# A change to a kernel

A Trainium2 kernel in raw Bass. Each change is traced through the code before it is run; then its result is given, and at the end why.

## The inputs

From the reference program:

~~~python
D_MODEL = 2048
BATCH = 1
SEQ = 256
DEPTH = 1
N_META = 16
BLOCK_Q = 128
ROPE_THETA = 500000.0
EPS = 1e-6
N_DIFF_HEADS = 8
DIFF_HEAD_DIM = 64
DIFF_V_DIM = 2 * DIFF_HEAD_DIM
DIFF_ROT_DIM = DIFF_HEAD_DIM // 4
N_FOX_HEADS = 8
FOX_HEAD_DIM = 128
N_BRANCH = 2
DIFF_QK_W = N_DIFF_HEADS * 2 * DIFF_HEAD_DIM
DIFF_V_W = N_DIFF_HEADS * DIFF_V_DIM
FOX_W = N_FOX_HEADS * FOX_HEAD_DIM
W_IN_SPLITS = (DIFF_QK_W, DIFF_QK_W, DIFF_V_W, FOX_W, FOX_W, FOX_W, N_FOX_HEADS, D_MODEL, D_MODEL)
W_IN_COLS = sum(W_IN_SPLITS)
PEER_HEADS = 8
PEER_N_KEYS = 128
PEER_N_EXPERTS = PEER_N_KEYS * PEER_N_KEYS
PEER_KEY_DIM = 128
PEER_HALF = PEER_KEY_DIM // 2
PEER_TOPK = 16
PEER_CHUNK = 128
kernel_name = 'hybrid_diff_fox_peer_meta'
_drawn_inputs = setup_inputs
def setup_inputs(seed: int = 0) -> dict:
    key = jax.random.key(seed)
    ks = jax.random.split(key, 24)
    f32 = jnp.float32
    nrm = lambda k, shape, sc: jax.random.normal(k, shape, f32) * sc
    L_ = DEPTH
    return {
        'x': nrm(ks[0], (BATCH, SEQ, D_MODEL), 1.0),
        'meta_tokens': nrm(ks[1], (N_META, D_MODEL), 1.0),
        'norm_mix_g': 1.0 + nrm(ks[2], (L_, D_MODEL), 0.02),
        'w_in': nrm(ks[3], (L_, D_MODEL, W_IN_COLS), D_MODEL ** -0.5),
        'b_forget': 2.0 + nrm(ks[4], (L_, N_FOX_HEADS), 0.5),
        'b_gate': nrm(ks[5], (L_, N_BRANCH, D_MODEL), 0.02),
        'diff_q_norm_g': 1.0 + nrm(ks[6], (L_, DIFF_HEAD_DIM), 0.02),
        'diff_k_norm_g': 1.0 + nrm(ks[7], (L_, DIFF_HEAD_DIM), 0.02),
        'fox_q_norm_g': 1.0 + nrm(ks[8], (L_, FOX_HEAD_DIM), 0.02),
        'fox_k_norm_g': 1.0 + nrm(ks[9], (L_, FOX_HEAD_DIM), 0.02),
        'lambda_q1': nrm(ks[10], (L_, DIFF_HEAD_DIM), 0.1),
        'lambda_k1': nrm(ks[11], (L_, DIFF_HEAD_DIM), 0.1),
        'lambda_q2': nrm(ks[12], (L_, DIFF_HEAD_DIM), 0.1),
        'lambda_k2': nrm(ks[13], (L_, DIFF_HEAD_DIM), 0.1),
        'diff_subln_g': 1.0 + nrm(ks[14], (L_, DIFF_V_DIM), 0.02),
        'w_branch_diff': nrm(ks[15], (L_, DIFF_V_W, D_MODEL), DIFF_V_W ** -0.5),
        'w_branch_fox': nrm(ks[16], (L_, FOX_W, D_MODEL), FOX_W ** -0.5),
        'w_out': nrm(ks[17], (L_, D_MODEL, D_MODEL), D_MODEL ** -0.5),
        'norm_peer_g': 1.0 + nrm(ks[18], (L_, D_MODEL), 0.02),
        'peer_w_query': nrm(ks[19], (L_, D_MODEL, PEER_HEADS * PEER_KEY_DIM), D_MODEL ** -0.5),
        'peer_sub_keys': nrm(ks[20], (L_, PEER_HEADS, 2, PEER_N_KEYS, PEER_HALF), PEER_HALF ** -0.5),
        'peer_expert_u': nrm(ks[21], (L_, PEER_N_EXPERTS, D_MODEL), D_MODEL ** -0.5),
        'peer_expert_v': nrm(ks[22], (L_, PEER_N_EXPERTS, D_MODEL), PEER_HEADS ** -0.5),
    }
def setup_inputs(seed=0):
    import zlib
    import numpy as np
    out = dict(_drawn_inputs(seed))
    spreads = {}
    factors = {'b_gate': 5.61,
     'diff_q_norm_g': 3.004,
     'diff_k_norm_g': 3.153,
     'fox_q_norm_g': 17.527,
     'fox_k_norm_g': 18.597,
     'lambda_q1': 6.328,
     'diff_subln_g': 9.302,
     'norm_peer_g': 11.389}
    for name, (base, spread) in spreads.items():
        noise = np.random.default_rng([zlib.crc32(name.encode()), seed]).standard_normal(out[name].shape)
        drawn = base * np.exp(spread * noise) if base else spread * noise
        out[name] = __import__('jax').numpy.asarray(drawn.astype(out[name].dtype))
    for name, factor in factors.items():
        out[name] = (out[name] * factor).astype(out[name].dtype)
    return out
~~~

## The kernel

This version passes the check below. Parts that the changes do not touch are left out, as marked.

~~~python
import numpy as np
from contextlib import ExitStack
import concourse.bass as bass
from concourse import mybir
F32 = mybir.dt.float32
F32R = mybir.dt.float32r
U32 = mybir.dt.uint32
BF16 = mybir.dt.bfloat16
ACT = mybir.ActivationFunctionType
ALU = mybir.AluOpType
AX = mybir.AxisListType
ds = bass.ds
P = 128
D = 2048
KC = D // P
# ... lines 16 to 20 left out
NK = 128
# ... lines 22 to 109 left out
        self.eng, self.sem, self.base, self.n = eng, sem, 0, 0
# ... lines 111 to 132 left out
def hybrid_layer(nc, stream, u_cols, u_rows, v_rows, x_t, params, consts, h1_rows, gates_at, cum_at, out):
    with ExitStack() as ctx:
        def sb(name, cols, dt=F32):
            return ctx.enter_context(nc.sbuf_tensor(name, [P, cols], dt))
        def sem(name):
            return ctx.enter_context(nc.semaphore(name))
        with nc.sbuf_tensor("squares", [P, SQUARES], F32R) as squares:
            pass
        arena = sb("arena", NK * T)
# ... lines 142 to 146 left out
        psum = ctx.enter_context(nc.psum_tensor("psum", [P, 8 * 512], F32))
        def bank(b, a=0, w=512):
            return psum[:, b * 512 + a:b * 512 + a + w]
        class Region:
            def __init__(self, a, b):
                self.a, self.b, self.first = a, b, a
            def take(self, w):
# ... lines 154 to 156 left out
                return arena[:, a:a + w]
# ... lines 158 to 220 left out
        rows = r_o.again().take(2 * D)
# ... lines 222 to 259 left out
        got = [top.take(D) for _ in range(RING)]
        acc = got[2]
        x_rows = psum[:, 4 * 512:4 * 512 + D]
        x_twice = h1T[:, 0:KC // 2, :].rearrange("p k t -> p (k t)").rearrange("p (k r t) -> p k r t", r=2, t=TS)
        slots = [raw[:, 0:D], raw[:, D:2 * D], top.take(D)]
# ... lines 265 to 268 left out
        W = arena[:, 0:NK * TD].rearrange("p (c t) -> p c t", c=NK)
# ... lines 270 to 282 left out
        last_hi, last_lo = (xr[:, n * KC * T + 512:n * KC * T + 512 + D] for n in range(2))
# ... lines 284 to 311 left out
        h1_low, h1_high, res, low_rows = arena[:, D:2 * D], arena[:, 2 * D:3 * D], got[0], got[1]
# ... lines 313 to 318 left out
        landed = [sem(f"half_landed{s}") for s in range(4)]
        hi_done, lo_done, half_done = sem("hi_done"), sem("lo_done"), sem("half_multiplied")
        bank_free, upper_done = sem("bank_free"), sem("upper_products")
        low_copied, low_added = sem("x_lo_half_copied"), sem("x_lo_half_added")
        loaded, x_loaded = sem("constants_loaded"), [sem(f"x_loaded{n}") for n in range(4)]
        first_loaded, params_loaded, sums_done = sem("first_constants_loaded"), sem("params_loaded"), sem("sums_done")
        wf_split, wf_rest = sem("forget_weights_hi"), sem("forget_weights_lo")
        sq_done, ms_done, std_done = sem("squares_done"), sem("mean_square_done"), sem("std_done")
        g_loaded, squared, gates_scaled, forget_low = (
            sem("norm_weights_loaded"), sem("head_squares"), sem("gates_scaled"), sem("forget_low_rows"))
        blank_set = sem("blank_columns_set")
        squares_low, means_exact, o_squared = sem("squares_low"), sem("means_exact"), sem("head_out_squares")
        h2_weighted, h1_summed = sem("h2_weighted"), sem("h1_squares_summed")
        normed, split_hi, split_lo = sem("normed"), sem("x_hi_done"), sem("x_lo_done")
        forget_ps, forget_z, forget_e = sem("forget_logits"), sem("forget_z"), sem("forget_ln")
        forget_abs, cum_done, cum_stored, cum_moved, lam_dots, lam_exp = (
            sem("forget_abs"), sem("cum_done"), sem("cum_stored"), sem("cum_moved"), sem("lambda_dots"),
            sem("lambda_exp"))
        dve_s, act_s = sem("vector_chain"), sem("scalar_chain")
        head_ms, head_std, head_normed = sem("head_mean_square"), sem("head_std"), sem("head_normed")
        rot_done, roped = sem("rope_swapped"), sem("roped")
        mask_keys, mask_ready, scored, masked, exped = sem("fox_mask_keys"), sem("fox_mask_ready"), sem("scored"), sem("masked"), sem("exponentials")
        prob_ready, vt_done, v_ready = sem("probabilities"), sem("v_transposed"), sem("v_ready")
        pt_done, pt_ready, pv_done, o_ready = sem("p_transposed"), sem("p_ready"), sem("pv_done"), sem("heads_out")
        sig_done, key_scores, scores_sb = sem("sigmoids"), sem("head_key_scores"), sem("head_scores_in_sbuf")
        rows_ps, rows_act, rows_out = sem("h1_rows_psum"), sem("h1_rows_in_sbuf"), sem("h1_rows_stored")
        sc_ready, sc_taken, best_ready, best_exp = (
            sem("head_scores_ready"), sem("head_scores_taken"), sem("head_best_ready"), sem("head_best_exp"))
        padding_set = sem("padding_set")
        zero_set, zeroed, picked = sem("zeros_set"), sem("gates_zeroed"), [sem(f"picks_ready{b}") for b in range(2)]
        moved = [sem(f"picks_moved{n}") for n in range(2)]
        x_rows_ps, x_doubled = sem("sparse_rows_psum"), sem("sparse_tokens_doubled")
        row_in, row_used = [sem(f"expert_rows_in{n}") for n in range(RING)], sem("expert_rows_used")
        low_part = sem("x_lo_products")
        dots_act, acc_zero = sem("sparse_gelu"), sem("accumulator_zeroed")
        acc_in, acc_moved, sparse_out, low_sb, low_products = (
            sem("accumulator_in"), sem("accumulator_moved"), sem("sparse_rows_summed"), sem("low_rows_in_sbuf"),
            sem("low_rows_multiplied"))
        res_sb, last_products = sem("high_rows_in_sbuf"), sem("last_products")
        low_bank_idle, low_residual, residual_in = (
            sem("low_banks_idle"), sem("low_residual_in_psum"), sem("residual_in_psum"))
        scattered = [sem(f"gates_scattered{b}") for b in range(2)]
        first_gates = [sem(f"first_gates_in{n}") for n in range(2)]
        gates_in, scaled = [sem(f"gates_in{n}") for n in range(2)], sem("weights_gated")
        o_ms, o_std_done, heads_normed = sem("head_out_mean_square"), sem("head_out_std"), sem("head_out_normed")
        w_hi, w_lo = sem("expert_weight_hi"), sem("expert_weight_lo")
        rows_back = [sem(f"h1_rows_back{n}") for n in range(2)]
        out_sb, stored = sem("out_in_sbuf"), sem("stored")
        block = ctx.enter_context(nc.Block())
        def hi_half(act, base, k):
            s = k % 4
            act.wait_ge(landed[s], base * 4 + 16 * (k // 4 + 1))
            nc.scalar.activation(whi[:, s * HALF:(s + 1) * HALF], raw[:, s * HALF:(s + 1) * HALF],
                                 ACT.Copy).then_inc(hi_done, 1)
        def lo_half(dve, base, k):
            s = k % 4
            dve.wait_ge(hi_done, base + k + 1)
            nc.vector.tensor_tensor(wlo[:, k % 2 * HALF:(k % 2 + 1) * HALF], raw[:, s * HALF:(s + 1) * HALF],
                                    f(whi[:, s * HALF:(s + 1) * HALF]), ALU.subtract).then_inc(lo_done, 1)
        def hi_block(act, b):
            act.wait_ge(block_landed[b % 3], 16 * (b // 3 + (b % 3 == 2)))
            nc.scalar.activation(whi[:, b % 2 * D:(b % 2 + 1) * D], slots[b % 3], ACT.Copy).then_inc(hi_done, 2)
        def lo_part(dve, b, parts):
            if 0 in parts:
                dve.wait_ge(hi_done, 2 * F_U + 2 * b + 2)
                dve.wait_ge(half_done, 2 * F_U + 2 * b - 2)
            halves = [t.rearrange("p (z n) -> p z n", z=2) for t in (slots[b % 3], f(whi[:, b % 2 * D:(b % 2 + 1) * D]))]
            at = slice(parts[0], parts[-1] + 1)
            nc.vector.tensor_tensor(lows[b % 2][:, at], *(t[:, at] for t in halves), ALU.subtract).then_inc(lo_done, len(parts))
        B_LAST = B_U + B_V - 1
        def last_hi_half(act, z):
            act.wait_ge(block_landed[B_LAST % 3], 16 * (B_LAST // 3 + (B_LAST % 3 == 2)))
            nc.scalar.activation(last_hi[:, z * HALF:(z + 1) * HALF], slots[B_LAST % 3][:, z * HALF:(z + 1) * HALF],
                                 ACT.Copy).then_inc(hi_done, 1)
        def last_lo_half(dve, z):
            at = slice(z * HALF, (z + 1) * HALF)
            dve.wait_ge(hi_done, 2 * F_U + 2 * B_LAST + z + 1)
            nc.vector.tensor_tensor(last_lo[:, at], slots[B_LAST % 3][:, at], f(last_hi[:, at]), ALU.subtract).then_inc(lo_done, 1)
        @block.sync
        def _(sp):
            def load_x(n):
                sp.dma_start(xT[:, 4 * n:4 * n + 4, :].rearrange("p k t -> p (k t)"),
                             x_t[:, 4 * n * L:4 * (n + 1) * L]).then_inc(x_loaded[n], 16)
            def load(h, s):
                sp.dma_start(raw[:, s * HALF:(s + 1) * HALF], stream[ds(h, 1), :, :].rearrange("a p n -> (a p) n")
                             ).then_inc(landed[s], 16)
            sp.dma_start(p_sb[:, 0:KC], params[:, 0:KC]).then_inc(g_loaded, 16)
            load_x(0)
            load(0, 0)
            load_x(1)
            load(1, 1)
            load_x(2)
            load_x(3)
            load(2, 2)
            sp.dma_start(c_sb[:, 0:FIRST_CONSTS], consts[:, 0:FIRST_CONSTS]).then_inc(first_loaded, 16)
            load(3, 3)
            sp.dma_start(p_sb[:, KC:], params[:, KC:]).then_inc(params_loaded, 16)
            sp.dma_start(c_sb[:, FIRST_CONSTS:], consts[:, FIRST_CONSTS:]).then_inc(loaded, 16)
            with sp.Fori(0, F_U // 2 - 1) as i:
                for s in range(4):
                    sp.wait_ge(lo_done, i * 4 + (s + 1))
                    load(i * 4 + (4 + s), s)
            def load_block(b):
                sp.dma_start(slots[b % 3], u_blocks[b] if b < B_U else v_blocks[b - B_U]).then_inc(block_landed[b % 3], 16)
            def load_gates(p):
                sp.dma_start(gate_in[p % 2], gates_at[:, 2 * p:2 * p + 2, :].rearrange("p c t -> p (c t)")
                             ).then_inc(gates_in[p % 2], 16)
            def move_picks(h):
                sp.wait_ge(picked[1], h + 1)
                if h > 1:
                    sp.wait_ge(moved[h % 2], 64 * (h // 2))
                at = slice(h * NS, (h + 1) * NS)
                for dst, side in ((dense, 0), (sparse, 1)):
                    for j in range(2):
                        sp.dma_start(dst[j * TS:(j + 1) * TS, :, at],
                                     mixed[h][side * TS:(side + 1) * TS, :, j * NS:(j + 1) * NS]).then_inc(moved[h % 2], 16)
            for s in range(4):
                n = 2 * F_U - 4 + s
                sp.wait_ge(lo_done, n + 1)
                load(n + 4, s)
                if s == 2:
                    move_picks(0)
            sp.wait_ge(x_rows_ps, 1)
            load_block(2)
            for n in range(B_U + B_V - 3):
                sp.wait_ge(lo_done, 2 * F_U + 2 * n + 2)
                load_block(n + 3)
                for h in range(HEADS):
                    if h and n == (route_at(2 * h, STEPS - 1) + 6) // 2:
                        move_picks(h)
                c = n - B_U
                if c == 1:
                    sp.wait_ge(row_used, ROWS)
                    sp.dma_start(acc[TS:P, :], h1_rows[TS:P, D:2 * D]).then_inc(acc_in, 16)
                if c % 2 == 0 and 0 <= c < B_V - 4:
                    sp.wait_ge(scaled, c + 2)
                    load_gates(c // 2 + 2)
            sp.dma_start(h1_low, h1_rows[:, 0:D]).then_inc(rows_back[0], 16)
            sp.wait_ge(sparse_out, 1)
            sp.dma_start(out[TD:T, :], res[TS:P, :]).then_inc(stored, 16)
            def store_bank(n):
                sp.wait_ge(out_sb, n + 1)
                sp.dma_start(out[0:P, n * 512:(n + 1) * 512], arena[:, n * 512:(n + 1) * 512]).then_inc(stored, 16)
            def store_low(j):
                half = slice(j * HALF, (j + 1) * HALF)
                sp.wait_ge(res_sb, j + 1)
                sp.dma_start(out[P:TD, half], res[0:TS, half]).then_inc(stored, 16)
            store_low(0)
            store_bank(0)
# ... lines 468 to 474 stand in the diff
            mm = nc.tensor.matmul
            def mul_half(base, k, acc, hi, lo, start, stop, split={}):
                s = k % 4
                pe.wait_ge(hi_done, base + k + 1)
                for c in range(8):
                    if c in split:
                        pe.wait_ge(split_lo, split[c])
                    w = whi[:, s * HALF + c * P:s * HALF + (c + 1) * P]
                    mm(acc, w, hi[c], start=start and c == 0, stop=False)
                    mm(acc, w, lo[c], start=False, stop=False)
                pe.wait_ge(lo_done, base + k + 1)
                s = k % 2
                for c in range(8):
                    last = mm(acc, wlo[:, s * HALF + c * P:s * HALF + (c + 1) * P], hi[c],
                              start=False, stop=stop and c == 7)
                last.then_inc(half_done, 1)
            def pair_half(base, k, b, both, hi, start, stop, split={}):
                s = k % 4
                pe.wait_ge(hi_done, base + k + 1)
                for c in range(8):
                    if c in split:
                        pe.wait_ge(split_lo, split[c])
                    mm(bank(b), whi[:, s * HALF + c * P:s * HALF + (c + 1) * P], both[c], start=start and c == 0, stop=False)
                pe.wait_ge(lo_done, base + k + 1)
                s = k % 2
                for c in range(8):
                    last = mm(bank(b, 0, T), wlo[:, s * HALF + c * P:s * HALF + (c + 1) * P], hi[c],
                              start=False, stop=stop and c == 7)
                last.then_inc(half_done, 1)
            def pair_block(base, k, b_free, b, both, hi):
                pe.wait_ge(bank_free, b_free)
                pair_half(base, k, b, both[0:8], hi[0:8], True, False)
                pair_half(base, k + 1, b, both[8:16], hi[8:16], False, True)
            def first_block():
                pe.wait_ge(bank_free, 1)
                for z in range(2):
                    pe.wait_ge(hi_done, z + 1)
                    for c in range(8):
                        k = 8 * z + c
                        pe.wait_ge(split_hi, k + 1)
                        mm(bank(0, 0, T), whi[:, z * HALF + c * P:z * HALF + (c + 1) * P], xhi[:, k, META:L], start=k == 0,
                           stop=False)
                    pe.wait_ge(lo_done, z + 1)
                    for c in range(8):
                        k = 8 * z + c
                        mm(bank(0, 0, T), wlo[:, z * HALF + c * P:z * HALF + (c + 1) * P], xhi[:, k, META:L], start=False,
# ... lines 521 to 526 left out
                    last.then_inc(half_done, 1)
# ... lines 528 to 612 left out
                        last = nc.tensor.transpose(psum[0:META, a:a + P], src[:, KEYS[0] + 2 * P:SC_W], C["ident"])
                        last.then_inc(pt_done, 1)
                    if p in (8, 9):
                        j = p - 8
                        pe.wait_ge(pt_ready, i * 2 + j + 1)
                        pe.wait_ge(o_ready, i * 2 + j + 1)
                        pe.wait_ge(v_ready, i * 2 + j + 1)
                        if j:
                            pe.wait_ge(squares_low, i * 3 + 3)
                            mean(bank(7, 0, T), "mean128", 0, T).then_inc(o_ms, 1)
                        mm(bank(2, j * T, T), v[j][:, 0:P], pT[j][:, 0:T], start=True, stop=False)
                        mm(bank(2, j * T + P - META, META + P), v[j][:, P:2 * P], pT[j][:, T:T + META + P],
                           start=False, stop=False)
                        mm(bank(2, j * T + T - META, META), v[j][:, 2 * P:3 * P], pT[j][:, T + META + P:PT_W],
                           start=False, stop=True).then_inc(pv_done, 1)
            head(0, True)
            with pe.Fori(1, HEADS) as i:
                head(i, False)
            def opening(base, free, hi, lo, pieces, banks, third=False):
                apart = banks[0] != banks[1]
                def piece_waits(ready, k):
                    at = k % 2 * 8
                    return {a - at: (ready, pieces + n + 1) for n, (a, _) in enumerate(PIECES) if at <= a < at + 8 and k < 2}
                def upper(k, a=0, b=8):
                    x, waits = hi[k % 2 * 8:k % 2 * 8 + 8], piece_waits(split_hi, k)
                    if a == 0:
                        if free is not None and k % 2 == 0:
                            pe.wait_ge(bank_free, free + k // 2 + 1)
                        pe.wait_ge(hi_done, base + k + 1)
                    for c in range(a, b):
                        if c in waits:
                            pe.wait_ge(*waits[c])
                        mm(bank(banks[k], 0, T), whi[:, k * HALF + c * P:k * HALF + (c + 1) * P], x[c],
                           start=(apart or k % 2 == 0) and c == 0, stop=False)
                def lower(k, a=0, b=8):
                    x = hi[k % 2 * 8:k % 2 * 8 + 8]
                    if a == 0:
                        pe.wait_ge(lo_done, base + k + 1)
                    for c in range(a, b):
                        last = mm(bank(banks[k], 0, T), wlo[:, k % 2 * HALF + c * P:k % 2 * HALF + (c + 1) * P], x[c],
                                  start=False, stop=(apart or k % 2 == 1) and c == 7)
                    return last
                def low_x(k):
                    x, waits = lo[k % 2 * 8:k % 2 * 8 + 8], piece_waits(split_lo, k)
                    for c in range(8):
                        if c in waits:
# ... lines 659 to 665 stand in the diff
                    upper(k, a, b)
                    last = lower(k, a, b)
                    if b == 8:
                        last.then_inc(upper_done, 1)
# ... lines 670 to 683 stand in the diff
                pe.wait_ge(bank_free, i * 2 + (F_BRANCH + q + 1))
                base = i * 4 + 2 * F_BRANCH
                pair_half(base, 2 * q, 2 + q % 2, both[0:8], hi[0:8], True, True)
                pair_half(base, 2 * q + 1, q % 2, both[8:16], hi[8:16], True, True)
            def keep_busy(n, b):
                for k in range(n):
                    mm(bank(b, 0, P), C["mean2048"], C["mean2048"], start=True, stop=True)
            keep_busy(6, 6)
            opening(2 * F_BRANCH, F_BRANCH, hi, lo, BRANCH_SPLITS, (2, 0, 3, 1))
            with pe.Fori(0, B_BRANCH // 2 - 1) as i:
                for q in range(2, 4):
                    branch_block(i, q)
            opening(2 * F_OUT, None, hi, lo, OUT_SPLITS, (4, 4, 5, 5))
            with pe.Fori(0, B_OUT // 2 - 1) as i:
                for q in range(2, 4):
                    pair_block(i * 4 + 2 * F_OUT, 2 * q, i * 2 + (F_OUT + q + 1), q + 2, both, hi)
            pe.wait_ge(h1_summed, 1)
            mm(bank(7, 0, T), C["mean2048"], h2_sq[:, 0, :], start=True, stop=False)
            for k in range(SUMMED, KC):
                pe.wait_ge(sq_done, 4 + k + 1)
                last = mm(bank(7, 0, T), C["mean2048"], h2_sq[:, k, :], start=False, stop=k == KC - 1)
            last.then_inc(ms_done, 1)
            def h1_to_rows(b, at, first, end):
                for k in range(first, end):
                    last = nc.tensor.transpose(bank(at, (k - first) * P, P), h1T[:, k, b * P:(b + 1) * P], C["ident"])
                last.then_inc(rows_ps, 1)
            pe.wait_ge(bank_free, 2 + F_QUERY)
            h1_to_rows(1, 0, KC // 2, KC)
            h1_to_rows(0, 2, 0, KC)
            pe.wait_ge(std_done, 2)
            h1_to_rows(1, 6, 0, KC // 2)
            pe.wait_ge(rows_act, 1)
            hi, both = [zhi[:, k] for k in range(KC)], [z_all[:, :, k] for k in range(KC)]
            lo = [zlo[:, k] for k in range(KC)]
            def head_scores(h):
                pe.wait_ge(bank_free, 2 + F_QUERY + h + 1)
                if h:
                    pe.wait_ge(scores_sb, h)
                for b in range(2):
                    for c in range(2):
                        r = slice(64 * c, 64 * c + 64)
                        last = mm(score_bank(h, c)[:, b * NK:(b + 1) * NK], qT[r, h, b * P:(b + 1) * P],
                                  C["sub_keys"][r, h * NK:(h + 1) * NK], start=True, stop=True)
                last.then_inc(key_scores, 1)
            keep_busy(2, 1)
            opening(2 * F_QUERY, F_QUERY, hi, lo, QUERY_SPLITS, (0, 0, 1, 1), True)
# ... lines 730 to 742 left out
            def expert_block(base, b, q):
                hi_w, at = whi[:, q % 2 * D:(q % 2 + 1) * D], U_BANKS[q]
# ... lines 745 to 756 left out
                last.then_inc(half_done, 2)
# ... lines 758 to 764 left out
            def value_block(base, c, first, idle=None, residual=None):
                q = c % 2
                hi_w = whi[:, q * D:(q + 1) * D]
# ... lines 768 to 804 left out
                for j in range(2):
                    part(0, j, psum, Whi[q][:, 0:P], True, False, True).then_inc(half_done, 1)
# ... lines 807 to 816 left out
            hi_w = [[t[:, n * 512:(n + 1) * 512] for n in range(4)] for t in (whi[:, 0:D], last_hi)]
# ... lines 818 to 837 left out
            for n in range(4):
# ... lines 839 to 843 left out
                last.then_inc(last_products, 1)
        @block.scalar
        def _(act):
# ... lines 847 to 866 left out
            act.wait_ge(half_done, 2)
            A(wf_hi, wf, ACT.Copy)
            A(wf_pad.rearrange("p k (r h) -> p k r h", h=HEADS), spread(wf.unsqueeze(2), 2, WF_LO // HEADS - 1),
              ACT.Copy).then_inc(wf_split, 1)
            act.wait_ge(first_loaded, 16)
            A(scal[:, 8:9], C["eps"], ACT.Sqrt)
            def token_factor():
                hi_half(act, 0, 4)
                act.wait_ge(loaded, 16)
                for name in exact:
                    last = A(exact[name], C[name], ACT.Copy)
# ... lines 878 to 882 left out
                A(fg[3][0:HEADS, :], psum[WF_LO:WF_W, 6 * 512:6 * 512 + L], ACT.Copy).then_inc(forget_low, 1)
# ... lines 884 to 892 left out
            def head(i, first):
                for p in range(PER_HEAD):
                    if p == 0 and not first:
                        hi_half(act, i * 20, 3)
                    if p == 9:
                        act.wait_ge(half_done, i * 20 + 2 * p + 1)
                        hi_half(act, i * 20, 2 * p + 4)
                        A(sm[:, 18:19], C["eps"], ACT.Sqrt)
                    if p == 4:
                        act.wait_ge(head_normed, i * 2 + 1)
                        for a, b in ((0, 32), (32, 0), (64, 96), (96, 64)):
                            last = A(rope_a[a:a + 32, :], qk[b:b + 32, 0:T + L], ACT.Copy)
                        last.then_inc(rot_done, 1)
                    act.wait_ge(half_done, i * 20 + 2 * p + 2)
                    if p in (0, 2):
                        at, n = QK_AT[names[p]]
                        A(qk_raw[:, at:at + n], bank(2, 0, T) if first and p == 0 else bank(p % 2, T, T), ACT.Copy
                          ).then_inc(low_copied, 1)
                    elif p > 5:
                        g = i * 4 + (p - 6)
                        A(gates[:, ds(g, 1), :].rearrange("p a t -> p (a t)"), bank(p % 2, T, T), ACT.Copy
# ... lines 914 to 943 left out
                    if p in (5, 6):
                        j, b = p - 5, (7, 5)[p - 5]
                        act.wait_ge(vt_done, i * 2 + j + 1)
                        A(v[j][0:META, 2 * P:3 * P], psum[0:META, b * 512 + 2 * P:b * 512 + 3 * P], ACT.Copy)
                        A(v[j][:, 0:2 * P], bank(b, 0, 2 * P), ACT.Copy).then_inc(v_ready, 1)
# ... lines 949 to 955 left out
                    if p in (8, 9):
# ... lines 957 to 961 left out
                        A(oT[:, ds(i, 1), j, :].rearrange("p a t -> p (a t)"), bank(2, j * T, T),
                          ACT.Copy).then_inc(o_ready, 1)
# ... lines 964 to 967 left out
            for a, b in PIECES:
                if a == HEADS:
                    act.wait_ge(heads_normed, HEADS)
                A(yhi[:, a:b, :], oT[:, a % HEADS:a % HEADS + b - a, 0 if a >= HEADS else 1, :],
                  ACT.Copy).then_inc(split_hi, 1)
# ... lines 973 to 978 left out
            def branch_low(i, m):
                q, j = m // 2, m % 2
                act.wait_ge(bank_free, i * 2 + (F_BRANCH + q + 2))
                A(br[j], bank(2 * (1 - j) + q, T, T), ACT.Copy).then_inc(low_copied, 1)
            def branch_hi(i, m):
                act.wait_ge(half_done, i * 4 + (2 * F_BRANCH + m + 1))
# ... lines 985 to 997 left out
            for a, b in PIECES:
                if a == HEADS // 2:
                    act.wait_ge(half_done, 2 * F_OUT)
                    branch_low(last, 3)
                act.wait_ge(bank_free, 2 + F_BRANCH + b)
                A(yhi[:, a:b, :], merged[:, a:b, :], ACT.Copy).then_inc(split_hi, 1)
            hi_half(act, last * 4 + 2 * F_BRANCH, 7)
            A(scal[:, 8:9], C["one"][:, 0:1], ACT.Sqrt)
            with act.Fori(0, B_OUT // 2) as i:
                for q in range(2):
                    for j in range(2):
                        act.wait_ge(half_done, i * 4 + (2 * F_OUT + 2 * q + j + 1))
# ... lines 1010 to 1017 left out
            A(rows[:, D + HALF:2 * D], bank(0, 0, HALF), ACT.Copy).then_inc(rows_act, 1)
            for a, b in PIECES:
                act.wait_ge(normed, b)
                A(zhi[:, a:b], h2[:, a:b, :].rearrange("p k (g t) -> p k g t", t=TS), ACT.Copy).then_inc(split_hi, 1)
            act.wait_ge(rows_ps, 3)
            A(rows[:, 0:D], bank(2, 0, D), ACT.Copy)
            A(rows[:, D:D + HALF], bank(6, 0, HALF), ACT.Copy).then_inc(rows_act, 1)
# ... lines 1025 to 1027 left out
            A(x_twice, spread(h2[:, :, TD:T].unsqueeze(2), 2, 2), ACT.Copy).then_inc(x_doubled, 1)
            def head_scores(h):
# ... lines 1030 to 1034 left out
                for c in range(2):
                    last = A(st[:, h, :, c, :], score_bank(h, c).rearrange("p (b n) -> p b n", b=2), ACT.Copy)
                last.then_inc(scores_sb, 1)
            def route_scores(t):
                act.wait_ge(scores_sb, t // 2 + 1)
                act.wait_ge(sc_taken, t + 1)
                A(sc, st[:, t // 2, 1 - t % 2, :, :], ACT.Copy).then_inc(sc_ready, 1)
            def route_gates(t):
                act.wait_ge(best_ready, t + 1)
                ch.link(A(neg_best, best[:, 0:1], ACT.Copy, scale=-1.0))
                A(gate_exp, best, ACT.Exp, bias=neg_best, accum_out=gate_sum[:, 0:1]).then_inc(best_exp, 1)
            for q in range(B_QUERY):
                act.wait_ge(half_done, 2 * F_QUERY + 2 * q + 2)
                A(qT[:, q, :], bank(q % 2, T, T), ACT.Copy).then_inc(low_copied, 1)
# ... lines 1049 to 1058 left out
            route_gates(1)
            route_scores(2)
            def one_weight(chunk):
                return W[:, ds(chunk, 1), :].rearrange("p a t -> p (a t)")
            act.wait_ge(zeroed, 16 * HEADS)
            def gelus(n):
                act.wait_ge(bank_free, F_U + n + 4)
                A(W[:, n:n + 2, :], W[:, n:n + 2, :], ACT.Gelu)
            def route_helps(n):
                for t in range(2, ROUTES):
                    if t > 2 and n == max(0, route_at(t, 0) // 2 - 2):
                        route_scores(t)
                    if n == route_at(t, 10) // 2 + 1:
                        route_gates(t)
            def weight_hi(chunk, q):
                act.wait_ge(scaled, chunk + 1)
                A(Whi[q], one_weight(chunk), ACT.Copy)
                A(Wagain[q], one_weight(chunk)[:, P:TD], ACT.Copy).then_inc(w_hi, 1)
            for n in range(B_U):
                if n == B_U - 1:
                    weight_hi(0, 0)
                act.wait_ge(half_done, 2 * F_U + 2 * n + 2)
                if n == 0:
                    head_scores(HEADS - 1)
                if n == B_U - 1:
                    act.wait_ge(scattered[0], 16 * TOPK * (HEADS - 2))
                A(one_weight(n), bank(U_BANKS[n % 4], TD, TD), ACT.Copy).then_inc(low_part, 1)
                hi_block(act, n + 2)
                if n and n % 2 == 0:
                    gelus(n - 2)
                route_helps(n)
                if n == B_U - 1:
                    gelus(n - 1)
            weight_hi(1, 1)
            for c in range(B_V - 2):
                act.wait_ge(half_done, 2 * F_V + 2 * c + 2)
                weight_hi(c + 2, c % 2)
                if c < B_V - 3:
                    hi_block(act, B_U + c + 2)
                if c >= B_V - 4:
                    last_hi_half(act, c - B_V + 4)
                if c == 0:
                    act.wait_ge(row_used, ROWS)
                    A(dots, dots, ACT.Gelu).then_inc(dots_act, 1)
            act.wait_ge(row_used, 2 * ROWS)
            for j in range(2):
# ... lines 1105 to 1115 stand in the diff
            nc.gpsimd.memset(zeros, 0.0).then_inc(zero_set, 1)
            pool.wait_ge(cum_done, 1)
            pool.dma_start(cum_at, fg[2][0:HEADS, :]).then_inc(cum_stored, 16)
            pool.wait_ge(cum_stored, 16)
            def load_keys(a, b):
                into = cum_at_work[:, a * L:b * L] if b <= KEYS_AT_WORK else r_low.again().take((b - a) * L)
                pool.dma_start(into, cum_at[a:b, :].rearrange("h t -> (h t)").unsqueeze(0)
                               .broadcast_to([P, (b - a) * L])).then_inc(cum_moved, 16)
            load_keys(0, 1)
            for n in range(2):
                pool.dma_start(cum_queries[:, n * HEADS:(n + 1) * HEADS],
                               cum_at[:, META + n * P:META + (n + 1) * P].rearrange("h q -> q h"),
                               allow_slow_non_contiguous=True).then_inc(cum_moved, 16)
            def mask_head(h):
                pool.wait_ge(masked, 3 * h)
                for n, keys in enumerate(KEYS):
                    at = slice(n * KEYS[0], n * KEYS[0] + keys)
                    nc.gpsimd.tensor_tensor(fox_mask[:, at], C["mask"][:, at], cum_keys[h][:, 0:keys],
                                            ALU.subtract).then_inc(mask_keys, 1)
                for n, keys in enumerate(KEYS):
                    at = slice(n * KEYS[0], n * KEYS[0] + keys)
                    pool.wait_ge(mask_keys, 2 * h + n + 1)
                    last = nc.gpsimd.tensor_scalar(fox_mask[:, at], fox_mask[:, at],
                                                   cum_queries[:, n * HEADS + h:n * HEADS + h + 1], None, ALU.add)
                last.then_inc(mask_ready, 1)
            pool.wait_ge(loaded, 16)
            pool.wait_ge(cum_moved, 48)
            mask_head(0)
            load_keys(1, KEYS_AT_WORK)
            load_keys(KEYS_AT_WORK, HEADS)
            pool.wait_ge(zero_set, 1)
            unset = gates_at.rearrange("p c t -> p (c t)")
            width = NK * TD // HEADS
            for h in range(HEADS):
                pool.wait_ge(o_ready, 2 * h + 1)
                pool.dma_start(unset[:, h * width:(h + 1) * width].rearrange("p (a n) -> p a n", n=P),
                               spread(zeros.unsqueeze(1), 1, width // P)).then_inc(zeroed, 16)
                if h:
                    pool.wait_ge(cum_moved, 80)
                    mask_head(h)
                for p in range(6, PER_HEAD):
                    g = gates[:, h * 4 + p - 6, :]
                    pool.wait_ge(bank_free, h * PER_HEAD + p + 3)
                    nc.gpsimd.tensor_tensor(g, g, factor_q, ALU.mult).then_inc(gates_scaled, 1)
            pool.wait_ge(zeroed, 16 * HEADS)
# ... lines 1161 to 1208 left out
            pool.dma_start(h1_high[0:TS, :], h1_rows[0:TS, D:2 * D]).then_inc(rows_back[1], 16)
        @block.vector
        def _(dve):
# ... lines 1212 to 1270 left out
            def head(i, first):
# ... lines 1272 to 1307 left out
                for p in range(PER_HEAD):
                    for j in range(2):
                        dve.wait_ge(half_done, i * 20 + 2 * p + j + 1)
# ... lines 1311 to 1420 left out
            def merge_product(i, q, j, first=False):
                dve.wait_ge(half_done, i * 4 + (2 * F_BRANCH + 2 * q + j + 1))
# ... lines 1423 to 1451 left out
            for n, (a, b) in enumerate(PIECES):
                if n == 1:
                    merge_product(last, 1, 1)
                    merge_sum(last, 1)
                    dve.wait_ge(half_done, 2 * F_OUT)
# ... lines 1457 to 1466 left out
            for k in range(KC):
                q = 4 + k % 2
                dve.wait_ge(half_done, 2 * F_OUT + 2 * k + 1)
                if k:
                    lo_half(dve, 2 * F_OUT, 2 * k + 2)
                dve.wait_ge(half_done, 2 * F_OUT + 2 * k + 2)
# ... lines 1473 to 1602 left out
            for k in range(2 * B_QUERY):
                dve.wait_ge(half_done, 2 * F_QUERY + k + 1)
# ... lines 1605 to 1622 left out
            def expert_sum(n):
                dve.wait_ge(half_done, 2 * F_U + 2 * n + 2)
                dve.wait_ge(low_part, n + 1)
                V.tensor_tensor(W[:, n, :], bank(U_BANKS[n % 4], 0, TD), W[:, n, :], ALU.add).then_inc(bank_free, 1)
            def expert_sums(n):
                dve.wait_ge(half_done, 2 * F_U + 2 * n + 4)
# ... lines 1629 to 1638 left out
                    lo_part(dve, n + 1, (0,))
                step(2 * n + 1)
                if n < B_U - 1:
                    lo_part(dve, n + 1, (1,))
                if n == B_U - 2:
                    gate_weights(0)
            weight_lo(0)
            expert_sum(B_U - 1)
            lo_part(dve, B_U, (0, 1))
            gate_weights(1)
            def bank_residual(n):
                dve.wait_ge(rows_back[0], 16)
                dve.wait_ge(half_done, 2 * F_V + 2 * (B_V - 3) + n // 2 + 1)
                V.tensor_tensor(bank(n), bank(n), h1_low[:, n * 512:(n + 1) * 512], ALU.add).then_inc(residual_in, 1)
            for c in range(B_V):
                n = B_U + c
                step(2 * n)
                if c < B_V - 2:
                    gate_weights(c + 2)
                step(2 * n + 1)
                if c == B_V - 2:
                    bank_residual(0)
                if c < B_V - 1:
                    weight_lo(c + 1)
                if c < B_V - 2:
                    lo_part(dve, n + 1, (0, 1))
                if c == B_V - 2:
                    for z in range(2):
                        last_lo_half(dve, z)
                if c in (B_V - 5, B_V - 4):
                    half = slice((c - B_V + 5) * HALF, (c - B_V + 6) * HALF)
                    rows_at = psum[0:TS, 2048 + half.start:2048 + half.stop]
                    dve.wait_ge(rows_back[1], 16)
                    dve.wait_ge(low_bank_idle, c - B_V + 6)
                    V.tensor_tensor(rows_at, rows_at, h1_high[0:TS, half], ALU.add).then_inc(low_residual, 1)
                if c == B_V - 6:
                    dve.wait_ge(acc_moved, 16)
                    V.tensor_tensor(res[TS:P, :], res[TS:P, :], acc[TS:P, :], ALU.add).then_inc(sparse_out, 1)
            def low_rows_out(j):
                half = slice(j * HALF, (j + 1) * HALF)
                dve.wait_ge(low_products, j + 1)
                dve.wait_ge(low_sb, j + 1)
                V.tensor_tensor(res[0:TS, half], psum[0:TS, 2048 + half.start:2048 + half.stop], low_rows[0:TS, half],
                                ALU.add).then_inc(res_sb, 1)
            bank_residual(1)
            low_rows_out(0)
            bank_residual(2)
            low_rows_out(1)
            bank_residual(3)
def lay_out(inputs):
    w_in = inputs["w_in"][0]
    n = HEADS * P
    cuts = np.cumsum([0, n, n, n, n, n, n, HEADS, D, D])
    dq, dk, dv, fq, fk, fv, wf, ga, gb = (w_in[:, a:b] for a, b in zip(cuts[:-1], cuts[1:]))
    gate_cols = np.concatenate([ga, gb], 1)
    half = np.r_[0:8, 16:40, 8:16, 40:64]
    turned = np.r_[half, 64 + half]
    dq, dk = (w.reshape(D, HEADS, P)[:, :, turned].reshape(D, n) for w in (dq, dk))
    order = []
    for h in range(HEADS):
        s = slice(h * P, (h + 1) * P)
        order += [dq[:, s], dk[:, s], fq[:, s], fk[:, s], dv[:, s], fv[:, s], gate_cols[:, h * 4 * P:(h + 1) * 4 * P]]
    branch = np.concatenate([inputs["w_branch_fox"][0], inputs["w_branch_diff"][0]], 0)
    cols = np.concatenate(order + [branch, inputs["w_out"][0], inputs["peer_w_query"][0]], 1)
    first = cols.reshape(KC, P, F_U, P).transpose(2, 1, 0, 3).reshape(F_U, P, D)
    u = inputs["peer_expert_u"][0].reshape(P, NK, KC, P).transpose(1, 3, 2, 0).reshape(B_U, P, D)
    u_rows, v_rows = (np.ascontiguousarray(inputs[n][0].reshape(P, NK, D).transpose(1, 0, 2).reshape(NK * P, D))
                      for n in ("peer_expert_u", "peer_expert_v"))
    stream = np.empty((F_U + 2, 2, P, HALF), np.float32)
    for at, part in ((0, first), (F_U, u[0:2])):
        stream[at:at + len(part)] = part.reshape(len(part), P, 2, HALF).transpose(0, 2, 1, 3)
    stream = stream.reshape(2 * F_U + 4, P, HALF)
    tokens = np.concatenate([inputs["meta_tokens"], inputs["x"][0]], 0)
    x_t = np.ascontiguousarray(tokens.T.reshape(KC, P, L).transpose(1, 0, 2).reshape(P, KC * L))
    at, width = columns(PARAMS)
    params = np.zeros((P, width), np.float32)
    def put(name, v):
        a, w = at[name]
        params[0:v.shape[0], a:a + w] = v
    put("g_mix", inputs["norm_mix_g"][0].reshape(KC, P).T)
    put("g_peer", inputs["norm_peer_g"][0].reshape(KC, P).T)
    put("b_gate", inputs["b_gate"][0].reshape(2 * KC, P).T)
    put("g_dq", np.tile(inputs["diff_q_norm_g"][0][half], 2)[:, None])
    put("g_dk", np.tile(inputs["diff_k_norm_g"][0][half], 2)[:, None])
    put("g_fq", inputs["fox_q_norm_g"][0][:, None])
    put("g_fk", inputs["fox_k_norm_g"][0][:, None])
    put("g_sub", inputs["diff_subln_g"][0][:, None])
    put("b_forget", inputs["b_forget"][0][:, None])
    lam = np.concatenate([inputs[n][0] for n in ("lambda_q1", "lambda_k1", "lambda_q2", "lambda_k2")])
    put("lambdas", np.broadcast_to(lam, (P, 256)))
    put("w_forget", wf.reshape(KC, P, HEADS).transpose(1, 0, 2).reshape(P, KC * HEADS))
    put("sub_keys", inputs["peer_sub_keys"][0].transpose(1, 3, 0, 2).reshape(P, HEADS * NK))
    return {"stream": stream, "u_cols": u.reshape(NK * P, D), "u_rows": u_rows, "v_rows": v_rows, "x_t": x_t, "params": params, "consts": shape_constants()}
def kernel(**inputs):
    import concourse.bacc as bacc
    from concourse.bass_utils import run_bass_kernel_spmd
    inputs = {k: np.asarray(v) for k, v in inputs.items()}
    arrays = lay_out(inputs)
    nc = bacc.Bacc("TRN2", target_bir_lowering=False, num_devices=1)
    aps = {n: nc.dram_tensor(n, a.shape, F32, kind="ExternalInput").ap() for n, a in arrays.items()}
    h1_rows = nc.dram_tensor("h1_rows", (P, 2 * D), F32, kind="Internal").ap()
    gates_at = nc.dram_tensor("gates", (P, NK, TD), F32, kind="Internal").ap()
    cum_at = nc.dram_tensor("cum_logf", (HEADS, L), F32, kind="Internal").ap()
    out = nc.dram_tensor("out", (T, D), F32, kind="ExternalOutput").ap()
    hybrid_layer(nc, aps["stream"], aps["u_cols"], aps["u_rows"], aps["v_rows"], aps["x_t"], aps["params"], aps["consts"], h1_rows, gates_at, cum_at, out)
    r = run_bass_kernel_spmd(nc, [arrays], core_ids=[0])
    return r.results[0]["out"].reshape(1, T, D)
~~~

## The check

Each version is built for the chip and then run in the instruction-level simulator with its race detector on. The run must end, and the outputs must be finite and agree with the reference within bounds. A version can fail by a data race, a semaphore race, a deadlock, NaN or inf, wrong values, a read of memory that it has not written, or a refusal by the build. The simulator fills memory that was never written with NaN and refuses most reads of bytes that still belong to an earlier tile. The race detector takes semaphore waits and drains, with what follows from them, as order. Queue order serves between TensorE's matmuls and transposes, except in the row-tile case below; on another engine it does not order a compute instruction's write after an earlier compute instruction's read, whatever the distance. It also counts as data races, when nothing orders them, two engines on one PSUM bank and 32-partition quadrant, reads included; two matmuls from different row tiles of one tiling mode into one bank and quadrant; and two Pool instructions in which different Q7 cores both read or both write the same 16 partitions, the cores being counted from each operand's start partition. A wait on an engine's compute instruction covers its earlier compute instructions. Most reads of SBUF or PSUM bytes last written under another tensor's name are refused, padding included.

## Change 1, to the kernel above

~~~diff
--- before.py
+++ after.py
@@ -468,7 +468,9 @@
             store_low(1)
             store_bank(1)
             store_bank(2)
-            sp.wait_ge(stored, 16 * 7)
+            sp.wait_ge(out_sb, 4)
+            sp.dma_start(out[0:P, 1536:1792], arena[:, 1536:1792]).then_inc(stored, 16)
+            sp.wait_ge(stored, 16 * 8)
             sp.wait_ge(rows_out, 16)
         @block.tensor
         def _(pe):
@@ -659,7 +661,7 @@
                             pe.wait_ge(*waits[c])
                         last = mm(bank(banks[k], T, T), whi[:, k * HALF + c * P:k * HALF + (c + 1) * P], x[c],
                                   start=(apart or k % 2 == 0) and c == 0, stop=(apart or k % 2 == 1) and c == 7)
-                    last.then_inc(half_done, 1)
+                    return last
                 for a, b in PIECES:
                     k = a // 8
                     a, b = a - 8 * k, b - 8 * k
@@ -670,14 +672,19 @@
                     if k == 0 or third:
                         upper(k + 2, a, b)
                 lower(2)
-                low_x(0)
+                low_x(0).then_inc(half_done, 1)
                 if not third:
                     upper(3)
                 if apart:
-                    low_x(1)
+                    low_x(1).then_inc(half_done, 1)
                 lower(3)
-                for k in range(2 if apart else 1, 4):
-                    low_x(k)
+                if third:
+                    low_x(2)
+                    low_x(1).then_inc(half_done, 2)
+                    low_x(3).then_inc(half_done, 1)
+                else:
+                    for k in range(2 if apart else 1, 4):
+                        low_x(k).then_inc(half_done, 1)
             hi, both = [yhi[:, k, :] for k in range(KC)], [y_both[:, k] for k in range(KC)]
             lo = [ylo[:, k, :] for k in range(KC)]
             def branch_block(i, q):
@@ -1105,11 +1112,14 @@
                 act.wait_ge(low_products, j + 1)
                 A(low_rows[0:TS, j * HALF:(j + 1) * HALF], psum[TS:P, 2048 + j * HALF:2048 + (j + 1) * HALF],
                   ACT.Copy).then_inc(low_sb, 1)
-            for n in range(4):
+            for n in range(3):
                 act.wait_ge(last_products, n + 1)
                 A(arena[:, n * 512:(n + 1) * 512], bank(n), ACT.Copy).then_inc(out_sb, 1)
-            act.wait_ge(out_sb, 4)
-            act.dma_start(out[0:P, 3 * 512:], arena[:, 3 * 512:4 * 512]).then_inc(stored, 16)
+            act.wait_ge(last_products, 4)
+            A(arena[:, 1536:1792], bank(3, 0, 256), ACT.Copy).then_inc(out_sb, 1)
+            A(arena[:, 1792:D], bank(3, 256, 256), ACT.Copy).then_inc(out_sb, 1)
+            act.wait_ge(out_sb, 5)
+            act.dma_start(out[0:P, 1792:D], arena[:, 1792:D]).then_inc(stored, 16)
         @block.gpsimd
         def _(pool):
             nc.gpsimd.memset(padded, 0.0).then_inc(padding_set, 1)
~~~

### Trace

1. The diff, in order.
 - Hunk 1 (sync): adds a wait `out_sb` 4 and a store of `arena[:, 1536:1792]` to `out[0:P, 1536:1792]`. The final `stored` wait goes from 16*7 to 16*8.
 - Hunk 2 (tensor): `low_x` returns `last` instead of incrementing `half_done`.
 - Hunk 3 (tensor): callers attach the increments. With `third`, the tail becomes `low_x(2)` (none), `low_x(1)` (+2), `low_x(3)` (+1). This touches PSUM banks 0 and 1, `whi` slots 0 to 3 and `half_done`.
 - Hunk 4 (scalar): the bank 3 copy is split into two 256-column copies with one `out_sb` increment each. ACT then waits `out_sb` 5 and stores columns 1792:2048.

2. Hunk 1, the count on `stored`. The increments are: `out[TD:T, :]` 1, `store_low(0)` and `store_low(1)` 2, `store_bank(0)`, `(1)`, `(2)` 3, the new SP store 1, the ACT store 1. That is 8 DMAs of 16 each, which is 128 and equals `16 * 8`. Several DMAs share this semaphore, which the Trainium skill's DMA page warns about for partial counts. The only printed wait is for the full total, so no partial count can meet it.

3. Hunk 1, the source bytes. Who writes `arena[:, 1536:1792]` before the SP store reads it? ACT increments `out_sb` at n = 0, 1, 2 (values 1, 2, 3), then at `A(arena[:, 1536:1792], bank(3, 0, 256), ...)` (value 4). Only ACT increments it in the printed lines. `sp.wait_ge(out_sb, 4)` is therefore met by the very copy that writes those columns. The next ACT copy writes 1792:2048, which is disjoint from what SP reads. The earlier waits `out_sb` n + 1 for n = 0, 1, 2 still match banks 0, 1, 2.

4. Hunk 4, the PSUM side. `bank(3, 0, 256)` is `psum[:, 1536:1792]` and `bank(3, 256, 256)` is `psum[:, 1792:2048]`, so together they cover bank 3 exactly once. Both come after `act.wait_ge(last_products, 4)`. Could PE or DVE still be on bank 3? The PE loop ends with `last.then_inc(last_products, 1)` on n = 3, its last product. `bank_residual(3)` on DVE writes bank 3, and its ordering against the last products lies in lines 818 to 843, left out. The first read of bank 3 occurs after the same wait as before, and the second ACT read is later still, so the split brings no access earlier. The operands are fp32 PSUM reads into SBUF, legal on ScalarE.

5. Hunk 4, the ACT store. `act.wait_ge(out_sb, 5)` is the completion of the second half copy, which wrote `arena[:, 1792:D]`. An instruction queue alone would not make a DMA see that write, and this wait does. The output columns 0:512, 512:1024, 1024:1536, 1536:1792 and 1792:2048 tile D = 2048 with no gap or overlap.

6. Hunk 2, callers of `low_x`. Is any call left without its increment? Non-third, apart (branch, banks 2, 0, 3, 1): `low_x(0).then_inc`, `low_x(1).then_inc`, then k = 2, 3, giving 4 increments in the old order. Non-third, not apart (out, banks 4, 4, 5, 5): k = 0, then 1, 2, 3, giving 4. Third (query, banks 0, 0, 1, 1): 1 + 2 + 1 = 4. `return last` stands at the level of `for c in range(8)`, so it returns the product for c = 7. Every later base count stays intact.

7. Hunk 3, accumulate flags. Low products write `bank(banks[k], T, T)` with start at `(apart or k % 2 == 0) and c == 0`. For query, `low_x(2)` starts in bank 1. By the PSUM page of the Trainium skill, a start clears the written bits of the whole bank over the quadrants touched, so an unfinished sum in `bank(1, 0, T)` would be lost. What writes `bank(1, 0, T)`? `upper(2)`, `upper(3)` (in the piece loop, since `third`), `lower(2)` and `lower(3)`. The order is `lower(2)`, `low_x(0)`, `lower(3)`, `low_x(2)`, so all four precede the start. Nothing adds to that half afterwards.

8. Does `low_x(1)`, now after `low_x(2)`, still accumulate? It writes `bank(0, T, T)` with start False. `low_x(0)` set those bits, and `low_x(2)` cleared only bank 1. `low_x(3)` adds to `bank(1, T, T)` with the bits that `low_x(2)` set. Each bank sees the same products in the same sequence as before.

9. Operands of the early `low_x(2)`. It reads `lo[0:8]` and `whi` slot 2. `piece_waits` gives waits only for `k < 2`, so `low_x(2)` has none of its own. Its `lo` pieces are those for which `low_x(0)` waited on `split_lo`, earlier on this same queue. Slot 2 was awaited by `upper(2)` with `hi_done` base + 3. `low_x(3)` reads `lo[8:16]`, and `low_x(1)` with the waits for that half still goes before it. Swapping 1 with 3 would have broken this, but the written order does not.

10. Early release through the merged increment. Values after base B = 2 * F_QUERY: `low_x(0)` B+1, `low_x(1)` B+3, `low_x(3)` B+4.
 - ACT at q = 0 waits `2 * F_QUERY + 2 * q + 2` = B+2, met only at B+3, when bank 0 holds both `low_x(0)` and `low_x(1)`. It reads `bank(0, T, T)` while PE works on bank 1, so there is no bank conflict.
 - At q = 1 it waits B+4, after `low_x(3)`, when bank 1 is complete.
 - DVE waits `2 * F_QUERY + k + 1`: k = 0 at B+1 as before, k = 1 and 2 both at B+3, k = 3 at B+4. The bodies in 1605 to 1622 are left out. A reader released at B+2 or B+3 finds halves 0, 1 and 2 all finished, because matmuls complete in program order.
 - Refilling `whi` slot 1 needs half 1 done, and slot 2 needs half 2 done; B+3 covers both. `wlo` reads ended with `lower(3)`, before B+3 in either order.
 - The middle trips (k = 4 and on) use `pair_block`, unchanged, starting from B+4.

11. Could holding back B+2 deadlock? Between B+1 and B+3 PE needs `lo_done` base + 4 for `lower(3)` and `split_lo` for `low_x(1)`. Both were also needed before B+2 in the old order. The inserted `low_x(2)` needs nothing new from DVE or ACT, so no cycle appears.

12. Is an increment of 2 from a matmul acceptable, and does it make a semaphore race? The expert block already has `last.then_inc(half_done, 2)` on PE. All increments come from one engine, whose matmuls complete in order, so a wait for B+2 has one instruction that can meet it.

13. Bank 1 before the opening: `h1_to_rows(1, 0, ...)` filled banks 0 and 1, ACT read them, and `pe.wait_ge(rows_act, 1)` closed that. `upper(2)` further waits on `bank_free`. No other printed reader touches bank 1 before B+4.

14. Weighing. No fault was found in either part. The riskiest new access is the early `low_x(2)`, whose start clears bank 1's bits; `lower(3)` standing directly before it closes that. Next is the SP store of half of bank 3's columns, closed by `sp.wait_ge(out_sb, 4)`. The remaining doubt lies in the left-out DVE and ACT bodies of the query stage. The forecast is a pass.

Verdict before the run: it passes the check (chance of passing: 94 in 100).

### Result

The version passed the check.

## Why change 1 passed

A near version failed with a data race:

~~~text
PsumBankConflict: PSUM bank conflict (core 0): Activation READ(psum) and the earlier DVE READ(psum) both use PSUM bank 3, partitions 0-31, and nothing orders them: the earlier instruction is DVE instruction #2381 and engine Activation is only synchronized with DVE instructions through #2380.
Prior Instruction I-10890 : DVE TensorCopy wait:S[last_products]>=4 out=[dt.float32@arena_set+1792:[[32768, 128], [1, 256]]] in=[dt.float32@psum_set+1792:[[4096, 128], [1, 256]]]  update:S[last_columns_in_sbuf]++1
[cut]
~~~

From that version to this one:

~~~diff
--- before.py
+++ after.py
@@ -365,5 +365,4 @@
         rows_back = [sem(f"h1_rows_back{n}") for n in range(2)]
         out_sb, stored = sem("out_in_sbuf"), sem("stored")
-        last_in_sb = sem("last_columns_in_sbuf")
         block = ctx.enter_context(nc.Block())
         def hi_half(act, base, k):
@@ -470,6 +469,6 @@
             store_bank(1)
             store_bank(2)
-            sp.wait_ge(last_in_sb, 1)
-            sp.dma_start(out[0:P, 1792:D], arena[:, 1792:D]).then_inc(stored, 16)
+            sp.wait_ge(out_sb, 4)
+            sp.dma_start(out[0:P, 1536:1792], arena[:, 1536:1792]).then_inc(stored, 16)
             sp.wait_ge(stored, 16 * 8)
             sp.wait_ge(rows_out, 16)
@@ -1119,6 +1118,7 @@
             act.wait_ge(last_products, 4)
             A(arena[:, 1536:1792], bank(3, 0, 256), ACT.Copy).then_inc(out_sb, 1)
-            act.wait_ge(out_sb, 4)
-            act.dma_start(out[0:P, 1536:1792], arena[:, 1536:1792]).then_inc(stored, 16)
+            A(arena[:, 1792:D], bank(3, 256, 256), ACT.Copy).then_inc(out_sb, 1)
+            act.wait_ge(out_sb, 5)
+            act.dma_start(out[0:P, 1792:D], arena[:, 1792:D]).then_inc(stored, 16)
         @block.gpsimd
         def _(pool):
@@ -1696,6 +1696,4 @@
             low_rows_out(1)
             bank_residual(3)
-            dve.wait_ge(last_products, 4)
-            V.tensor_copy(arena[:, 1792:D], bank(3, 256, 256)).then_inc(last_in_sb, 1)
 def lay_out(inputs):
     w_in = inputs["w_in"][0]
~~~

The easiest place to break was the split of bank 3's last copy. `A(arena[:, 1536:1792], bank(3, 0, 256), ...)` and `A(arena[:, 1792:D], bank(3, 256, 256), ...)` both run on ScalarE after `act.wait_ge(last_products, 4)`, so two engines never read the bank together.

In the near version VectorE took the upper half with `V.tensor_copy(arena[:, 1792:D], bank(3, 256, 256))`, released by the same `last_products` value. Nothing ordered it with ScalarE's read. The message names that copy as DVE #2381 (`psum_set+1792`, `S[last_products]>=4`) against an Activation read of bank 3, partitions 0-31. ScalarE was synchronized only through #2380, likely `bank_residual(3)`. Disjoint columns do not help: the PSUM page counts any two engines on one bank and quadrant, reads included. It measured ScalarE and VectorE reads colliding on trn2; this kernel's chip run is not run.

The stores hold: `out_sb` 4 and 5 cover their own columns, and eight stores give `16 * 8`.

In the query opening, `low_x(2)` starts in bank 1 only after `lower(3)`, bank 1's last upper-part product, so the cleared bits cost nothing. `low_x(1).then_inc(half_done, 2)` and `low_x(3)` bring the count to base + 4, and the + 2 is posted only when halves 1 and 2 are done.

The trace in hindsight. The trace was right. Step 7 decides the reordered products and steps 3 to 5 the tail. Step 4 checked PE and VectorE against bank 3 but did not single out that keeping both half copies on one engine is what avoids the conflict.

Step 9 leans on `PIECES`, whose values are left out. Step 10's "use `pair_block`" for k = 4 and on is a guess about lines 730 to 742, and its VectorE bodies are left out too. Step 13 omits `keep_busy(2, 1)`, a PE write to bank 1 before the opening, harmless by queue order.

The pass settles, for the simulator, step 4's doubt about `bank_residual(3)` against the last products and step 10's about the query readers.

To carry over. When the final evacuation of a PSUM bank is split, check which engine makes each copy: two engines released by one semaphore value, with nothing else ordering them, collide on a shared bank and 32-partition quadrant even at disjoint columns, while two copies on one engine do not.
